# A change to a kernel

A Trainium2 kernel in raw Bass for eight cores. Each change is traced through the code before it is run; then its result is given, and at the end why.

## The inputs

From the reference program:

~~~python
D_MODEL = 1024
BATCH = 8
SEQ = 2048
DEPTH = 4
HEAD_DIM = 64
CONV_WIDTH = 3 * D_MODEL // 8
POOL_WIDTH = D_MODEL // 4
SGU_WIDTH = D_MODEL - CONV_WIDTH - POOL_WIDTH
CONV_HEADS = CONV_WIDTH // HEAD_DIM
SGU_HEADS = SGU_WIDTH // HEAD_DIM
POOL_WINDOWS = (2, 4, 8, 16)
POOL_GROUPS = len(POOL_WINDOWS)
POOL_GROUP_DIM = POOL_WIDTH // POOL_GROUPS
CONV_K = 3
CHUNK = 128
MIX_WIDTH = CONV_WIDTH + POOL_WIDTH + SGU_WIDTH
IN_WIDTH = 3 * CONV_WIDTH + POOL_WIDTH + 2 * SGU_WIDTH
D_FF = -(-8 * D_MODEL // (3 * 256)) * 256
ALPHA = float((2 * DEPTH) ** 0.25)
BETA = float((8 * DEPTH) ** -0.25)
LN_EPS = 1e-5
kernel_name = "hybrid_conv_pool_sgu_deepnorm"
def setup_inputs(seed: int = 0) -> dict:
    key = jax.random.key(seed)
    ks = jax.random.split(key, 16)
    f32 = jnp.float32
    nrm = lambda k, shape: jax.random.normal(k, shape, dtype=f32)
    x = nrm(ks[0], (BATCH, SEQ, D_MODEL))
    w_in = nrm(ks[1], (DEPTH, D_MODEL, IN_WIDTH)) * D_MODEL ** -0.5
    w_conv = nrm(ks[2], (DEPTH, CONV_K, CONV_WIDTH)) * CONV_K ** -0.5
    w_pool = nrm(ks[3], (DEPTH, POOL_GROUPS, POOL_GROUP_DIM, POOL_GROUP_DIM)) * POOL_GROUP_DIM ** -0.5
    pool_scale = 1.0 + 0.1 * nrm(ks[4], (DEPTH, POOL_WIDTH))
    sgu_ln_g = 1.0 + 0.1 * nrm(ks[5], (DEPTH, SGU_WIDTH))
    w_spatial = nrm(ks[6], (DEPTH, SGU_HEADS, CHUNK, CHUNK)) * CHUNK ** -0.5
    b_spatial = 1.0 + 0.1 * nrm(ks[7], (DEPTH, SGU_HEADS, CHUNK))
    w_o = nrm(ks[8], (DEPTH, MIX_WIDTH, D_MODEL)) * (MIX_WIDTH ** -0.5) * BETA
    ln1_g = 1.0 + 0.1 * nrm(ks[9], (DEPTH, D_MODEL))
    ln1_b = 0.02 * nrm(ks[10], (DEPTH, D_MODEL))
    w_gate_up = nrm(ks[11], (DEPTH, D_MODEL, 2 * D_FF)) * D_MODEL ** -0.5
    w_down = nrm(ks[12], (DEPTH, D_FF, D_MODEL)) * (D_FF ** -0.5) * BETA
    ln2_g = 1.0 + 0.1 * nrm(ks[13], (DEPTH, D_MODEL))
    ln2_b = 0.02 * nrm(ks[14], (DEPTH, D_MODEL))
    return {"x": x, "w_in": w_in, "w_conv": w_conv, "w_pool": w_pool,
            "pool_scale": pool_scale, "sgu_ln_g": sgu_ln_g, "w_spatial": w_spatial,
            "b_spatial": b_spatial, "w_o": w_o, "ln1_g": ln1_g, "ln1_b": ln1_b,
            "w_gate_up": w_gate_up, "w_down": w_down, "ln2_g": ln2_g, "ln2_b": ln2_b}
~~~

## The kernel

This version passes the check below. Parts that the changes do not touch are left out, as marked.

~~~python
import numpy as np
import concourse.bass as bass
import concourse.mybir as mybir
from concourse.bass_utils import run_bass_kernel_spmd
from contextlib import ExitStack
F32 = mybir.dt.float32
BF16 = mybir.dt.bfloat16
AF = mybir.ActivationFunctionType
ALU = mybir.AluOpType
AX = mybir.AxisListType.X
DEPTH = 4
D = 1024
SEQ = 2048
NT = 16
NG = 4
C0 = 384
PW = 256
SW = 384
DFF = 2816
NFF = DFF // 128
ALPHA = float((2 * DEPTH) ** 0.25)
EPS = 1e-5
POOL_WINDOWS = (2, 4, 8, 16)
SLABS = ((0, 12), (12, 10))
SLOTS = 8
LOADS = 77
CHUNKS = (("p", 0), ("p", 1), ("xa", 0), ("gc", 0), ("gb", 0), ("xa", 1), ("gc", 1), ("gb", 1),
          ("xa", 2), ("gc", 2), ("gb", 2), ("u", 0), ("u", 1), ("u", 2))
CHUNK_AT = {c: (q // 2, q % 2) for q, c in enumerate(CHUNKS)}
CHUNK_COL = {"xa": 0, "gb": C0, "gc": 2 * C0, "p": 3 * C0, "u": 3 * C0 + PW}
V_COL = 3 * C0 + PW + SW
# ... lines 32 to 45 left out
def vtile(l, i):
    return 16 * l + i
def pair(l, n, c):
    return 2 * (4 * l + n) + c
def triple(l, n, j):
    return 3 * (4 * l + n) + j
def unit(l, n, u):
    return 5 * (4 * l + n) + u
def otile(l, i, nh):
    return 96 * l + 2 * i + nh
def dtile(l, h, s, i, nh):
    return 96 * l + 32 + 16 * (2 * h + s) + 2 * i + nh
def norm(l, w, i):
    return 32 * l + 16 * w + i
def group(l, h, m):
    return 22 * (2 * l + h) + m
def gload(h, m):
    return 11 + 33 * h + m + (6 if m >= 12 else 0)
def dload(h, s, q):
    return 11 + 33 * h + (12, 28)[s] + q
def build_program():
    nc = bass.Bass("TRN2", target_bir_lowering=False, dynamic_dma_scratch_size=4096)
    dr = lambda name, shape, dt=F32, kind="ExternalInput": nc.dram_tensor(name, shape, dt, kind=kind)
# ... lines 69 to 87 left out
    with ExitStack() as es:
        sb = lambda n, s, d=F32: es.enter_context(nc.sbuf_tensor(n, s, d))
        sem = lambda n: es.enter_context(nc.semaphore(n))
        X = sb("X", [128, NT, D])
        XT = sb("XT", [128, 8, SEQ], BF16)
        BIG = sb("BIG", [128, 8 * SEQ], BF16)
        W = [sb(f"W{r}", [128, 2048], BF16) for r in range(SLOTS)]
        VW = sb("VW", [128, 3, 1536], BF16)
        GBUF = sb("GBUF", [128, D])
        BBUF = sb("BBUF", [128, D])
        ident_b = sb("ident_b", [128, 128], BF16)
        maskT = sb("maskT", [128, 128])
        WMT = sb("WMT", [128, 6, 128], BF16)
        BT = sb("BT", [128, 3, 128])
        GSG = [sb(f"GSG{p}", [128, 3]) for p in range(2)]
        WC = [sb(f"WC{p}", [128, 3, 3]) for p in range(2)]
        PSC = [sb(f"PSC{p}", [128, 2]) for p in range(2)]
        WPBD = [sb(f"WPBD{p}", [128, 2, 128], BF16) for p in range(2)]
        PINV = sb("PINV", [128, 2, 16])
        PINVW = sb("PINVW", [128, 2])
        FLAG = sb("FLAG", [128, 1])
        CNH = sb("CNH", [128, 8])
        CEPS = sb("CEPS", [128, 8])
        HALO = sb("HALO", [128, 5, 16])
        VN = [sb(f"VN{p}", [128, SW], BF16) for p in range(5)]
        XB = [sb(f"XB{p}", [128, D], BF16) for p in range(2)]
        SQ = sb("SQ", [128, D], BF16)
        VR = sb("VR", [128, 4 * SW])
        TR = sb("TR", [128, 6 * 528])
        ER = sb("ER", [128, 3 * 512])
        SM = [sb(f"SM{p}", [128, 8, 6]) for p in range(6)]
        MV = sb("MV", [128, 32, 6])
        PS = [es.enter_context(nc.psum_tensor(f"P{b}", [128, 512], F32)) for b in range(8)]
        VB = [VR[:, SW * p:SW * (p + 1)] for p in range(4)]
        TB = [TR[:, 528 * p:528 * (p + 1)] for p in range(6)]
        EB = [ER[:, 512 * p:512 * (p + 1)] for p in range(3)]
        MIX = BIG[:].rearrange("p (k t) -> p k t", t=SEQ)
        ACT_ = BIG[:, 0:12 * 1024].rearrange("p (k t) -> p k t", t=1024)
        SPARE = [BIG[:, 12 * 1024 + 1024 * q:12 * 1024 + 1024 * (q + 1)].bitcast(F32) for q in range(4)]
        FU = [VR[:, 0:512], VR[:, 512:1024]]
        FV = [VR[:, 1024:1536], EB[0]]
        FW = [EB[1], EB[2]]
        FG = [SPARE[0], SPARE[1]]
        BX = TR[:, 0:3072].bitcast(BF16).rearrange("p (j k t) -> p j k t", j=3, t=512)
        d_x = [sem(f"d_x{i}") for i in range(NT)]
        d_id, d_const, d_par, d_wsp, d_gb, d_wp, d_out = (sem(n) for n in ("d_id", "d_const", "d_par", "d_wsp", "d_gb", "d_wp", "d_out"))
        d_w = [sem(f"d_w{r}") for r in range(SLOTS)]
        d_v = [sem(f"d_v{r}") for r in range(2)]
        d_xt = [sem(f"d_xt{r}") for r in range(2)]
        m_v, m_p, m_po, m_xa, m_gc, m_gb, m_u, m_sg, m_out, m_tr, m_fu, m_fv, m_fx, m_fy, m_fv2, m_fx2, m_fu2 = (
            sem(n) for n in ("m_v", "m_p", "m_po", "m_xa", "m_gc", "m_gb", "m_u", "m_sg", "m_out", "m_tr",
                             "m_fu", "m_fv", "m_fx", "m_fy", "m_fv2", "m_fx2", "m_fu2"))
        a_vg, a_vq, a_p, a_po, a_xa, a_tb, a_u, a_sq, a_cast, a_xt, a_fu, a_fv, a_fw, a_g1, a_g2 = (
            sem(n) for n in ("a_vg", "a_vq", "a_p", "a_po", "a_xa", "a_tb", "a_u", "a_sq", "a_cast", "a_xt", "a_fu", "a_fv", "a_fw", "a_g1", "a_g2"))
        (v_id, v_cast0, v_sum, v_mean, v_m2, v_var, v_vn, v_pch, v_pd, v_z, v_y, v_conv, v_sga, v_sg, v_wmt, v_res, v_nm, v_ve, v_gam, v_beta,
         v_wsum, v_bsum, v_c21, v_c12, v_c11, v_t22, v_wread, v_bread) = (
            sem(n) for n in ("v_id", "v_cast0", "v_sum", "v_mean", "v_m2", "v_var", "v_vn", "v_pch", "v_pd", "v_z", "v_y", "v_conv", "v_sga", "v_sg",
                             "v_wmt", "v_res", "v_nm", "v_ve", "v_gam", "v_beta", "v_wsum", "v_bsum", "v_c21", "v_c12", "v_c11", "v_t22", "v_wread", "v_bread"))
        g_init, g_veps, g_vpow, g_vsub, g_halo, g_keep, g_padd, g_lpow, g_c22, g_o1, g_o2 = (
            sem(n) for n in ("g_init", "g_veps", "g_vpow", "g_vsub", "g_halo", "g_keep", "g_padd", "g_lpow", "g_c22", "g_o1", "g_o2"))
        where = {}
        def slot(l, pos):
            return (LOADS * l + pos) % SLOTS
        def loaded(l, pos):
            return 16 * ((LOADS * l + pos) // SLOTS + 1)
        def used_up(k):
            l, pos = divmod(k, LOADS)
            if pos < 7:
                c, j = CHUNKS[2 * pos + 1]
                if c == "p":
                    return m_p, pair(l, 3, j) + 1
                return {"xa": m_xa, "gc": m_gc, "gb": m_gb, "u": m_u}[c], triple(l, 3, j) + 1
            if pos < 11:
                return m_out, otile(l, 15, 1) + 1
            h, p = divmod(pos - 11, 33)
            if p < 12:
                return m_fu2, group(l, h, p) + 1
            if p < 18:
                return m_out, dtile(l, h, 0, 7, 1) + 1
            if p < 28:
                return m_fu2, group(l, h, p - 6) + 1
            return m_out, dtile(l, h, 1, 7, 1) + 1
        def tset(l, n, u):
            s = 3 * (unit(l, n, u) % 2)
            return TB[s], TB[s + 1], TB[s + 2]
        def set_free(l, n, u):
            k = unit(l, n, u) - 2
            if k < 0:
                return None
            g, q = divmod(k, 5)
            return (m_po, 2 * g + q + 1) if q < 2 else (v_conv, 3 * g + q - 2 + 1)
        v3 = lambda h: h.rearrange("p (h d) -> p h d", d=64)
        def tensor_program(e):
            freed = []
            def bank(key, done, value):
                k = len(freed)
                if k >= 8:
                    e.wait_ge(*freed[k - 8])
                freed.append((done, value))
                where[key] = k % 8
                return PS[k % 8]
            def transposes(q):
                e.wait_ge(v_cast0, q + 1)
                o = bank(("t", q), a_xt, q + 1)[:].bitcast(BF16).rearrange("p (k t) -> p k t", t=128)
                for k in range(8):
                    r = e.transpose(o[:, k, :], XB[q % 2][:, k * 128:(k + 1) * 128], ident_b[:])
                r.then_inc(m_tr, 1)
# ... lines 195 to 207 left out
            def chunk(l, n, c, j, signal, done, value):
                pos, half = CHUNK_AT[(c, j)]
                if n == 0 and half == 0:
                    e.wait_ge(d_w[slot(l, pos)], loaded(l, pos))
                o = bank((c, l, n, j), done, value)
                w = W[slot(l, pos)][:].rearrange("p (h kc n) -> p h kc n", h=2, n=128)
                for k in range(8):
                    r = e.matmul(o[:], lhsT=w[:, half, k, :], rhs=XT[:, k, n * 512:(n + 1) * 512], start=(k == 0), stop=(k == 7))
                r.then_inc(signal, 1)
            def pool_out(l, n, c):
                if n == 0 and c == 0:
                    e.wait_ge(d_wp, 64 * (l + 1))
                e.wait_ge(v_pd, pair(l, n, c) + 1)
                z, ta, tb = tset(l, n, c)
                o = bank(("po", l, n, c), a_po, pair(l, n, c) + 1)
                e.matmul(o[:], lhsT=WPBD[l % 2][:, c, :], rhs=ta.bitcast(BF16)[:, 0:512], start=True, stop=True).then_inc(m_po, 1)
            def spatial(l, n, j):
                if j == 0:
                    e.wait_ge(v_vn, vtile(l, 4 * n + 3) + 1)
                    if n == 0:
                        e.wait_ge(v_wmt, 2 * (l + 1))
                o = bank(("sg", l, n, j), v_sg, triple(l, n, j) + 1)
                for t in range(4):
                    vn = VN[vtile(l, 4 * n + t) % 5]
                    for h in range(2):
                        r = e.matmul(o[64 * h:64 * h + 64, t * 128:(t + 1) * 128], lhsT=vn[:, (2 * j + h) * 64:(2 * j + h + 1) * 64], rhs=WMT[:, 2 * j + h, :],
                                     start=True, stop=True)
                r.then_inc(m_sg, 1)
            def out_tile(l, i, nh):
# ... lines 237 to 244 left out
                k0 = otile(l, i, nh)
                o = bank(("o", k0), v_res, k0 + 1)
                for k in range(8):
                    w = W[slot(l, 7 + k // 2)][:].rearrange("p (kc n) -> p kc n", n=D)
                    r = e.matmul(o[:], lhsT=MIX[:, k, i * 128:(i + 1) * 128], rhs=w[:, k % 2, nh * 512:(nh + 1) * 512], start=(k == 0), stop=(k == 7))
                r.then_inc(m_out, 1)
            def gate_up(l, h, m):
                g = group(l, h, m)
                c0 = 1024 * h
                w = W[slot(l, gload(h, m))][:].rearrange("p (b k n) -> p b k n", b=4, n=128)
                s = VW[:, g % 3, :].rearrange("p (b k n) -> p b k n", b=3, n=128)
                e.wait_ge(v_wsum, g + 1)
                if m == 0:
                    e.wait_ge(v_bsum, 2 * (2 * l + h) + 2)
                def product(o, lhs, rhs, first, signal):
                    for k in range(4):
                        r = e.matmul(o[:], lhsT=lhs[:, k, :], rhs=rhs(k), start=(first and k == 0), stop=(k == 3), skip_group_check=not first)
                    r.then_inc(signal, 1)
                ou = bank(("fu", g), v_t22, g + 1)
                product(ou, s[:, 1], lambda k: XT[:, k, c0:c0 + 512], True, m_fu)
                ov = bank(("fv", g), a_fw, g + 1)
                product(ov, s[:, 2], lambda k: XT[:, 4 + k, c0 + 512:c0 + 1024], True, m_fv)
                ox = bank(("fx", g), a_g1, g + 1)
                product(ox, w[:, 3], lambda k: XT[:, 4 + k, c0:c0 + 512], True, m_fx)
                oy = bank(("fy", g), v_c12, g + 1)
                product(oy, w[:, 0], lambda k: XT[:, k, c0 + 512:c0 + 1024], True, m_fy)
                e.wait_ge(a_fv, g + 1)
                product(ov, s[:, 0], lambda k: BX[:, 0, k, :], False, m_fv2)
                e.wait_ge(v_c21, g + 1)
                product(ox, w[:, 1], lambda k: BX[:, 2, k, :], False, m_fx2)
                e.wait_ge(a_fu, g + 1)
                product(ou, w[:, 2], lambda k: BX[:, 1, k, :], False, m_fu2)
            def down(l, h, s):
                m0, nk = SLABS[s]
                for q in range(nk // 2):
                    e.wait_ge(d_w[slot(l, dload(h, s, q))], loaded(l, dload(h, s, q)))
                ws = [W[slot(l, dload(h, s, q))][:].rearrange("p (kc n) -> p kc n", n=D) for q in range(nk // 2)]
                def products(o, i, nh, ks):
                    for k in ks:
                        r = e.matmul(o[:], lhsT=ACT_[:, k, i * 128:(i + 1) * 128], rhs=ws[k // 2][:, k % 2, nh * 512:(nh + 1) * 512], start=(k == 0), stop=(k == nk - 1))
                    return r
                e.wait_ge(g_o2, group(l, h, m0 + nk - 2) + 1)
                first = [bank(("o", dtile(l, h, s, 0, nh)), v_res, dtile(l, h, s, 0, nh) + 1) for nh in range(2)]
                for nh in range(2):
                    products(first[nh], 0, nh, range(nk - 1))
                e.wait_ge(g_o1, group(l, h, m0 + nk - 1) + 1)
                e.wait_ge(g_o2, group(l, h, m0 + nk - 1) + 1)
                for nh in range(2):
                    products(first[nh], 0, nh, (nk - 1,)).then_inc(m_out, 1)
                for i in range(1, 8):
                    for nh in range(2):
                        o = bank(("o", dtile(l, h, s, i, nh)), v_res, dtile(l, h, s, i, nh) + 1)
                        products(o, i, nh, range(nk)).then_inc(m_out, 1)
            e.wait_ge(v_id, 1)
            for q in range(4):
                transposes(q)
            for l in range(DEPTH):
                for n in range(NG):
                    first = l == 0 and n < NG - 1
                    for t in range(4):
                        value_tile(l, 4 * n + t)
                    if l > 0:
                        e.wait_ge(d_xt[0], 16 * (norm(l - 1, 1, 4 * n + 2) // 2 + 1))
                    chunk(l, n, "p", 0, m_p, a_p, pair(l, n, 0) + 1)
# ... lines 309 to 325 left out
                for h in range(2):
                    for s, (m0, nm) in enumerate(SLABS):
                        for m in range(m0, m0 + nm):
                            gate_up(l, h, m)
                        down(l, h, s)
        def scalar_program(e):
            def evict(q):
                e.wait_ge(m_tr, q + 1)
                p = PS[where[("t", q)]][:].bitcast(BF16).rearrange("p (k t) -> p k t", t=128)
                e.activation(out=XT[:, :, q * 128:(q + 1) * 128], in_=p, func=AF.Copy).then_inc(a_xt, 1)
            def value_gelu(l, i):
                k = vtile(l, i)
                e.wait_ge(m_v, k + 1)
                if k >= 4:
                    e.wait_ge(v_vn, k - 4 + 1)
                p = PS[where[("v", k)]]
                e.activation(out=VB[k % 4], in_=p[:, 0:SW], func=AF.Gelu).then_inc(a_vg, 1)
                e.wait_ge(a_vg, k + 1)
                e.activation(out=p[:, 0:SW], in_=VB[k % 4], func=AF.Square).then_inc(a_vq, 1)
            def pool_in(l, n, c):
                e.wait_ge(m_p, pair(l, n, c) + 1)
                e.wait_ge(g_halo, unit(l, n, c) + 1)
                z, ta, tb = tset(l, n, c)
                e.activation(out=z[:, 16:528], in_=PS[where[("p", l, n, c)]][:], func=AF.Copy).then_inc(a_p, 1)
            def pool_out(l, n, c):
                e.wait_ge(m_po, pair(l, n, c) + 1)
                e.activation(out=MIX[:, 3 + c, n * 512:(n + 1) * 512], in_=PS[where[("po", l, n, c)]][:], func=AF.Identity,
                             scale=PSC[l % 2][:, c:c + 1]).then_inc(a_po, 1)
            def conv_xa(l, n, j):
                e.wait_ge(m_xa, triple(l, n, j) + 1)
                e.wait_ge(g_halo, unit(l, n, 2 + j) + 1)
                z, ta, tb = tset(l, n, 2 + j)
                e.activation(out=ta[:, 0:512], in_=PS[where[("xa", l, n, j)]][:], func=AF.Copy).then_inc(a_xa, 1)
            def conv_tap(l, n, j):
                e.wait_ge(v_z, triple(l, n, j) + 1)
                z, ta, tb = tset(l, n, 2 + j)
                e.activation(out=tb[:, 0:512], in_=z[:, 16:528], func=AF.Copy, scale=WC[l % 2][:, j, 2:3]).then_inc(a_tb, 1)
            def gate_gelu(l, n, j):
                k = triple(l, n, j)
                e.wait_ge(m_u, k + 1)
                if k >= 3:
                    e.wait_ge(v_sg, k - 3 + 1)
                e.activation(out=EB[j], in_=PS[where[("u", l, n, j)]][:], func=AF.Gelu).then_inc(a_u, 1)
            def squares(l, w, i):
                k = norm(l, w, i)
                e.wait_ge(v_nm, k + 1)
                e.activation(out=SQ[:], in_=X[:, i, :], func=AF.Square, bias=MV[:, k % 32, 2:3], accum_out=MV[:, k % 32, 3:4]).then_inc(a_sq, 1)
            def cast(l, w, i):
                k = norm(l, w, i)
                if l == DEPTH - 1 and w == 1:
                    return
                e.wait_ge(v_beta, k + 1)
                if k >= 2:
                    e.wait_ge(d_xt[k % 2], 16 * (k // 2))
                else:
                    e.wait_ge(m_tr, 16)
                e.activation(out=XB[k % 2][:], in_=X[:, i, :], func=AF.Copy).then_inc(a_cast, 1)
            def copy_u(g):
                e.wait_ge(m_fu, g + 1)
                if g >= 2:
                    e.wait_ge(g_o1, g - 2 + 1)
                e.activation(out=FU[g % 2], in_=PS[where[("fu", g)]][:], func=AF.Copy).then_inc(a_fu, 1)
            def copy_v(g):
                e.wait_ge(m_fv, g + 1)
                if g >= 2:
                    e.wait_ge(g_o2, g - 2 + 1)
                e.activation(out=FV[g % 2], in_=PS[where[("fv", g)]][:], func=AF.Copy).then_inc(a_fv, 1)
            def copy_w(g):
                e.wait_ge(m_fv2, g + 1)
                e.activation(out=FW[g % 2], in_=PS[where[("fv", g)]][:], func=AF.Copy).then_inc(a_fw, 1)
            def silu_1(g):
                e.wait_ge(v_c11, g + 1)
                e.activation(out=FG[g % 2], in_=PS[where[("fx", g)]][:], func=AF.Silu).then_inc(a_g1, 1)
            def silu_2(g):
                e.wait_ge(g_c22, g + 1)
                e.activation(out=FV[g % 2], in_=FV[g % 2], func=AF.Silu).then_inc(a_g2, 1)
            for q in range(4):
                evict(q)
            for l in range(DEPTH):
                e.wait_ge(d_par, 144 * (l + 1))
                for n in range(NG):
                    first = l == 0 and n < NG - 1
                    for t in range(4):
                        if n == 0 and l > 0 and t < 3:
                            cast(l - 1, 1, 13 + t)
                        value_gelu(l, 4 * n + t)
                    pool_in(l, n, 0)
                    pool_in(l, n, 1)
                    if first:
                        evict(4 * n + 4)
                    for j in range(3):
# ... lines 417 to 428 left out
                for h in range(2):
                    for s, (m0, nm) in enumerate(SLABS):
                        for m in range(m0, m0 + nm):
                            g = group(l, h, m)
                            copy_u(g)
                            copy_v(g)
                            if m > m0:
                                silu_2(g - 1)
                            copy_w(g)
# ... lines 438 to 447 left out
        def vector_program(e):
            chain = [0]
            def value_stats(l, i):
# ... lines 451 to 453 left out
                e.tensor_reduce(out=r(0), in_=v3(VB[k % 4]), axis=AX, op=ALU.add).then_inc(v_sum, 1)
                e.tensor_reduce(out=r(1), in_=v3(PS[where[("v", k)]][:, 0:SW]), axis=AX, op=ALU.add).then_inc(v_sum, 1)
                e.wait_ge(v_sum, 2 * k + 1)
                e.tensor_scalar(out=r(2), in0=r(0), scalar1=1.0 / 64, scalar2=None, op0=ALU.mult).then_inc(v_mean, 1)
                e.wait_ge(v_mean, k + 1)
                e.tensor_tensor(out=r(3), in0=r(2), in1=r(2), op=ALU.mult).then_inc(v_m2, 1)
                e.wait_ge(v_m2, k + 1)
                e.wait_ge(v_sum, 2 * k + 2)
                e.scalar_tensor_tensor(out=r(4), in0=r(1), scalar=1.0 / 64, in1=r(3), op0=ALU.mult, op1=ALU.subtract).then_inc(v_var, 1)
            def value_norm(l, i):
                k = vtile(l, i)
                e.wait_ge(g_vsub, k + 1)
                e.wait_ge(g_vpow, k + 1)
                if k >= 5:
                    e.wait_ge(m_sg, 3 * ((k - 5) // 4) + 3)
                e.tensor_tensor(out=v3(VN[k % 5][:]), in0=v3(VB[k % 4]), in1=SM[k % 6][:, 6, :].unsqueeze(2).to_broadcast([128, 6, 64]), op=ALU.mult).then_inc(v_vn, 1)
            def follow(inst):
                chain[0] += 1
                inst.then_inc(v_pch, 1)
            def pooling(l, n, c):
                z, ta, tb = tset(l, n, c)
                e.wait_ge(g_padd, pair(l, n, c) + 1)
                sh, st = (2, 3) if c == 0 else (8, 15)
                if c == 1:
# ... lines 478 to 490 left out
            def conv_z(l, n, j):
                k = triple(l, n, j)
                z, ta, tb = tset(l, n, 2 + j)
                e.wait_ge(m_gc, k + 1)
                e.wait_ge(a_xa, k + 1)
                e.tensor_tensor(out=z[:, 16:528], in0=PS[where[("gc", l, n, j)]][:], in1=ta[:, 0:512], op=ALU.mult).then_inc(v_z, 1)
            def conv_taps(l, n, j):
                k = triple(l, n, j)
                z, ta, tb = tset(l, n, 2 + j)
                e.wait_ge(a_tb, k + 1)
                e.scalar_tensor_tensor(out=tb[:, 0:512], in0=z[:, 15:527], scalar=WC[l % 2][:, j, 1:2], in1=tb[:, 0:512], op0=ALU.mult, op1=ALU.add).then_inc(v_y, 1)
                e.wait_ge(v_y, 2 * k + 1)
                e.scalar_tensor_tensor(out=tb[:, 0:512], in0=z[:, 14:526], scalar=WC[l % 2][:, j, 0:1], in1=tb[:, 0:512], op0=ALU.mult, op1=ALU.add).then_inc(v_y, 1)
            def conv_out(l, n, j):
                k = triple(l, n, j)
                z, ta, tb = tset(l, n, 2 + j)
                e.wait_ge(m_gb, k + 1)
                e.wait_ge(v_y, 2 * k + 2)
                e.tensor_tensor(out=MIX[:, j, n * 512:(n + 1) * 512], in0=PS[where[("gb", l, n, j)]][:], in1=tb[:, 0:512], op=ALU.mult).then_inc(v_conv, 1)
            def spatial_bias(l, n, j):
                k = triple(l, n, j)
                m = PS[where[("sg", l, n, j)]][:].rearrange("p (a t) -> p a t", t=128)
                e.wait_ge(m_sg, k + 1)
                e.scalar_tensor_tensor(out=m, in0=m, scalar=GSG[l % 2][:, j:j + 1], in1=BT[:, j, :].unsqueeze(1).to_broadcast([128, 4, 128]),
                                       op0=ALU.mult, op1=ALU.add).then_inc(v_sga, 1)
            def spatial_gate(l, n, j):
                k = triple(l, n, j)
                e.wait_ge(v_sga, k + 1)
                e.wait_ge(a_u, k + 1)
                e.tensor_tensor(out=MIX[:, 5 + j, n * 512:(n + 1) * 512], in0=PS[where[("sg", l, n, j)]][:], in1=EB[j], op=ALU.mult).then_inc(v_sg, 1)
            def spatial_weights(l):
                e.wait_ge(d_wsp, 32 * (l + 1))
                if l > 0:
                    e.wait_ge(m_sg, triple(l - 1, 3, 2) + 1)
                for k in range(2):
                    e.tensor_tensor(out=WMT[:, 3 * k:3 * k + 3, :], in0=SPARE[2 + k][:, 0:384].rearrange("p (h t) -> p h t", t=128),
                                    in1=maskT[:].unsqueeze(1).to_broadcast([128, 3, 128]), op=ALU.mult).then_inc(v_wmt, 1)
            def residual(k, i, nh, alpha, kn):
                xs = X[:, i, nh * 512:(nh + 1) * 512]
                e.wait_ge(m_out, k + 1)
                e.scalar_tensor_tensor(out=xs, in0=xs, scalar=alpha, in1=PS[where[("o", k)]][:], op0=ALU.mult, op1=ALU.add,
                                       accum_out=None if kn is None else MV[:, kn % 32, nh:nh + 1]).then_inc(v_res, 1)
            def mean(l, w, i):
                k = norm(l, w, i)
                last = otile(l, i, 1) if w == 0 else dtile(l, i // 8, 1, i % 8, 1)
                e.wait_ge(v_res, last + 1)
                mv = MV[:, k % 32, :]
                e.tensor_scalar(out=mv[:, 2:3], in0=mv[:, 0:1], scalar1=mv[:, 1:2], scalar2=-1.0 / D, op0=ALU.add, op1=ALU.mult).then_inc(v_nm, 1)
            def variance(l, w, i):
                k = norm(l, w, i)
                mv = MV[:, k % 32, :]
                e.wait_ge(a_sq, k + 1)
                e.tensor_scalar(out=mv[:, 4:5], in0=mv[:, 3:4], scalar1=1.0 / D, scalar2=EPS, op0=ALU.mult, op1=ALU.add).then_inc(v_ve, 1)
            def gamma(l, w, i):
                k = norm(l, w, i)
                if i == 0:
                    e.wait_ge(d_gb, 32 * (2 * l + w + 1))
                e.wait_ge(a_sq, k + 1)
                e.scalar_tensor_tensor(out=X[:, i, :], in0=X[:, i, :], scalar=MV[:, k % 32, 2:3], in1=GBUF[:], op0=ALU.add, op1=ALU.mult).then_inc(v_gam, 1)
            def beta(l, w, i):
                k = norm(l, w, i)
                e.wait_ge(v_gam, k + 1)
                e.wait_ge(g_lpow, k + 1)
                e.scalar_tensor_tensor(out=X[:, i, :], in0=X[:, i, :], scalar=MV[:, k % 32, 5:6], in1=BBUF[:], op0=ALU.mult, op1=ALU.add).then_inc(v_beta, 1)
            def token_sums(l, h, c):
                at = 1024 * h + 256 * c
# ... lines 557 to 559 left out
                if l + h > 0:
                    e.wait_ge(m_fu2, group(l, h, 0))
                cols = slice(256 * c, 256 * c + 256)
                n1 = XT[:, :, at:at + 256].rearrange("p (b k) t -> p b k t", b=2)
                n2 = XT[:, :, at + 512:at + 768].rearrange("p (b k) t -> p b k t", b=2)
                e.scalar_tensor_tensor(out=BX[:, 0, :, cols], in0=n1[:, 0], scalar=-1.0, in1=n2[:, 1], op0=ALU.mult, op1=ALU.subtract).then_inc(v_bread, 1)
                e.tensor_tensor(out=BX[:, 1:3, :, cols], in0=n1, in1=n2, op=ALU.add).then_inc(v_bread, 1)
                e.wait_ge(v_bread, 2 * (2 * (2 * l + h) + c) + 2)
                b12_b21 = [[8 * SEQ, 128], [4 * SEQ - 512, 2], [SEQ, 4], [1, 256]]
                b22_b11 = [[8 * SEQ, 128], [-4 * SEQ - 512, 2], [SEQ, 4], [1, 256]]
                e.tensor_tensor(out=bass.AP(XT, at + 512, b12_b21), in0=bass.AP(XT, at + 512, b12_b21), in1=bass.AP(XT, 4 * SEQ + at + 512, b22_b11),
                                op=ALU.subtract).then_inc(v_bsum, 1)
            def weight_sums_1(l, h, m):
                g = group(l, h, m)
                pos = gload(h, m)
                w = W[slot(l, pos)]
                e.wait_ge(d_w[slot(l, pos)], loaded(l, pos))
                if g >= 3:
                    e.wait_ge(m_fu2, g - 3 + 1)
                b = w[:].rearrange("p (b n) -> p b n", n=512)
                s = VW[:, g % 3, :].rearrange("p (b n) -> p b n", n=512)
                e.tensor_tensor(out=s[:, 0:2, :], in0=bass.AP(w, 0, [[2048, 128], [1024, 2], [1, 512]]), in1=b[:, 3, :].unsqueeze(1).to_broadcast([128, 2, 512]), op=ALU.add).then_inc(v_wread, 1)
                e.tensor_tensor(out=s[:, 2, :], in0=b[:, 0, :], in1=b[:, 1, :], op=ALU.add).then_inc(v_wread, 1)
            def weight_sums_2(l, h, m):
                e.wait_ge(v_wread, 2 * group(l, h, m) + 2)
                w = W[slot(l, gload(h, m))]
                e.tensor_tensor(out=bass.AP(w, 512, [[2048, 128], [512, 2], [1, 512]]), in0=bass.AP(w, 512, [[2048, 128], [-512, 2], [1, 512]]),
                                in1=bass.AP(w, 1536, [[2048, 128], [-512, 2], [1, 512]]), op=ALU.subtract).then_inc(v_wsum, 1)
            def sum_21(g):
                e.wait_ge(m_fx, g + 1)
                e.wait_ge(a_fu, g + 1)
                e.tensor_tensor(out=FU[g % 2], in0=PS[where[("fx", g)]][:], in1=FU[g % 2], op=ALU.add).then_inc(v_c21, 1)
            def sum_12(g):
                e.wait_ge(m_fy, g + 1)
                e.wait_ge(a_fv, g + 1)
                e.tensor_tensor(out=FV[g % 2], in0=PS[where[("fy", g)]][:], in1=FV[g % 2], op=ALU.add).then_inc(v_c12, 1)
            def sum_11(g):
                e.wait_ge(m_fx2, g + 1)
                e.wait_ge(a_fw, g + 1)
                e.tensor_tensor(out=PS[where[("fx", g)]][:], in0=PS[where[("fx", g)]][:], in1=FW[g % 2], op=ALU.subtract).then_inc(v_c11, 1)
            def part_22(g):
                e.wait_ge(m_fu2, g + 1)
                e.wait_ge(v_c11, g + 1)
                e.tensor_tensor(out=FW[g % 2], in0=FW[g % 2], in1=PS[where[("fu", g)]][:], op=ALU.add).then_inc(v_t22, 1)
            def cast_in(i):
                e.wait_ge(d_x[i], 16)
                if i >= 2:
                    e.wait_ge(m_tr, i - 2 + 1)
                e.tensor_copy(out=XB[i % 2][:], in_=X[:, i, :]).then_inc(v_cast0, 1)
            e.wait_ge(d_id, 16)
            e.tensor_copy(out=ident_b[:], in_=VB[0][:, 0:128]).then_inc(v_id, 1)
            for i in range(4):
                cast_in(i)
            e.wait_ge(d_const, 64)
            spatial_weights(0)
            for l in range(DEPTH):
                e.wait_ge(d_par, 144 * (l + 1))
                for n in range(NG):
                    first = l == 0 and n < NG - 1
                    for t in range(4):
                        if n == 0 and l > 0 and t < 2:
                            if t == 0:
                                variance(l - 1, 1, 15)
# ... lines 623 to 659 left out
                        variance(l, 0, i - 1)
                    if i < NT:
                        mean(l, 0, i)
                    if 1 <= i < 9:
                        gamma(l, 0, i - 1)
                    if 2 <= i < 10:
                        beta(l, 0, i - 2)
                    if i in (11, 12):
                        weight_sums_1(l, 0, i - 11)
                        weight_sums_2(l, 0, i - 11)
                    if i in (13, 14):
                        token_sums(l, 0, i - 13)
                for h in range(2):
                    for s, (m0, nm) in enumerate(SLABS):
                        for m in range(m0, m0 + nm):
                            g = group(l, h, m)
                            sum_21(g)
                            sum_12(g)
                            if m + 2 < m0 + nm:
                                weight_sums_1(l, h, m + 2)
                                weight_sums_2(l, h, m + 2)
                            sum_11(g)
                            part_22(g)
                        if h == 0 and s == 0 and l + 1 < DEPTH:
                            spatial_weights(l + 1)
                        for i in range(8):
                            t = 8 * h + i
                            if s == 0:
                                gamma(l, h, i + (0 if h else 8))
                                residual(dtile(l, h, 0, i, 0), t, 0, ALPHA, None)
                                beta(l, h, i + (0 if h else 8))
                                residual(dtile(l, h, 0, i, 1), t, 1, ALPHA, None)
                            else:
                                residual(dtile(l, h, 1, i, 0), t, 0, 1.0, norm(l, 1, t))
                                residual(dtile(l, h, 1, i, 1), t, 1, 1.0, norm(l, 1, t))
                                if i >= 1:
                                    variance(l, 1, t - 1)
                                mean(l, 1, t)
                                if h == 0 and i in (3, 4):
                                    token_sums(l, 1, i - 3)
                                if h == 1 and i >= 1:
                                    gamma(l, 1, t - 1)
# ... lines 702 to 716 left out
        def gpsimd_program(e):
# ... lines 718 to 733 left out
            def value_weights(l):
                if l > 0:
                    e.wait_ge(m_fu2, group(l - 1, 1, 21) + 1)
                for q in range(2):
                    e.dma_start(out=VW[:, q, :], in_=w_v_d[l, q]).then_inc(d_v[q], 16)
            def pool_weights(l):
                for c in range(2):
                    for h in range(2):
                        e.dma_start(out=WPBD[l % 2][h * 64:(h + 1) * 64, c, h * 64:(h + 1) * 64], in_=w_pool_d[l, 2 * c + h]).then_inc(d_wp, 16)
            def value_sub(l, i):
                k = vtile(l, i)
                e.wait_ge(v_mean, k + 1)
                e.tensor_tensor(out=v3(VB[k % 4]), in0=v3(VB[k % 4]), in1=SM[k % 6][:, 2, :].unsqueeze(2).to_broadcast([128, 6, 64]),
                                op=ALU.subtract).then_inc(g_vsub, 1)
            def value_rstd(l, i):
                k = vtile(l, i)
                r = lambda q: SM[k % 6][:, q, :]
                e.wait_ge(v_var, k + 1)
                e.tensor_tensor(out=r(5), in0=r(4), in1=CEPS[:, 0:6], op=ALU.add).then_inc(g_veps, 1)
                e.wait_ge(g_veps, k + 1)
                e.tensor_tensor(out=r(6), in0=r(5), in1=CNH[:, 0:6], op=ALU.pow).then_inc(g_vpow, 1)
            def halo(l, n, u):
                z, ta, tb = tset(l, n, u)
                free = set_free(l, n, u)
                if free is not None:
                    e.wait_ge(*free)
                if n == 0 and u == 0 and l > 0:
                    e.wait_ge(m_fu2, group(l - 1, 1, 21) + 1)
                if n == 0:
                    e.memset(z[:, 0:16], 0.0).then_inc(g_halo, 1)
                else:
                    e.wait_ge(g_keep, (3 * l + n - 1) * 5 + u + 1)
                    e.tensor_copy(out=z[:, 0:16], in_=HALO[:, u, :]).then_inc(g_halo, 1)
            def keep(l, n, u):
                if n < NG - 1:
                    z, ta, tb = tset(l, n, u)
                    if u < 2:
                        e.wait_ge(a_p, pair(l, n, u) + 1)
                    else:
                        e.wait_ge(v_z, triple(l, n, u - 2) + 1)
                    e.tensor_copy(out=HALO[:, u, :], in_=z[:, 512:528]).then_inc(g_keep, 1)
            def pool_add(l, n, c):
                z, ta, tb = tset(l, n, c)
                e.wait_ge(a_p, pair(l, n, c) + 1)
                e.wait_ge(g_halo, unit(l, n, c) + 1)
                e.tensor_tensor(out=ta[:, 1:528], in0=z[:, 1:528], in1=z[:, 0:527], op=ALU.add).then_inc(g_padd, 1)
            def rstd(l, w, i):
                k = norm(l, w, i)
                e.wait_ge(v_ve, k + 1)
                e.tensor_tensor(out=MV[:, k % 32, 5:6], in0=MV[:, k % 32, 4:5], in1=CNH[:, 0:1], op=ALU.pow).then_inc(g_lpow, 1)
            def gated(l, h, m):
                g = group(l, h, m)
                ml = m - 12 if m >= 12 else m
                e.wait_ge(v_t22, g + 1)
                e.wait_ge(v_c12, g + 1)
                e.tensor_tensor(out=FW[g % 2], in0=FV[g % 2], in1=FW[g % 2], op=ALU.subtract).then_inc(g_c22, 1)
                e.wait_ge(a_g1, g + 1)
                e.wait_ge(v_c21, g + 1)
                e.tensor_tensor(out=ACT_[:, ml, 0:512], in0=FG[g % 2], in1=FU[g % 2], op=ALU.mult).then_inc(g_o1, 1)
                e.wait_ge(a_g2, g + 1)
                e.wait_ge(g_c22, g + 1)
                e.tensor_tensor(out=ACT_[:, ml, 512:1024], in0=FV[g % 2], in1=FW[g % 2], op=ALU.mult).then_inc(g_o2, 1)
            e.memset(CEPS[:], EPS).then_inc(g_init, 1)
            e.memset(CNH[:], -0.5).then_inc(g_init, 1)
            for p in range(2):
                e.memset(WPBD[p][:], 0.0).then_inc(g_init, 1)
            value_weights(0)
            loads_to(8)
            e.wait_ge(g_init, 4)
            pool_weights(0)
            for l in range(DEPTH):
                base = LOADS * l
                for n in range(NG):
                    for t in range(4):
                        if n == 0 and l > 0 and t == 0:
                            rstd(l - 1, 1, 15)
                        value_sub(l, 4 * n + t)
# ... lines 811 to 851 left out
        def sync_program(e):
            def norm_params(l, w):
                for buf, name in ((GBUF, f"ln{w + 1}_g"), (BBUF, f"ln{w + 1}_b")):
                    e.dma_start(out=buf[:], in_=bass.AP(ln_h[name], l * D, [[0, 128], [1, D]])).then_inc(d_gb, 16)
            def mixer_params(l):
                p = l % 2
                for k in range(2):
                    e.dma_start(out=SPARE[2 + k][:, 0:384].rearrange("p (h t) -> p h t", t=128), in_=w_spT_d[l][:, 3 * k:3 * k + 3, :]).then_inc(d_wsp, 16)
                for j in range(3):
                    for h in range(2):
                        e.dma_start(out=BT[64 * h:64 * h + 64, j, :], in_=bass.AP(b_sp_h, l * 768 + (2 * j + h) * 128, [[0, 64], [1, 128]])).then_inc(d_par, 16)
                e.dma_start(out=GSG[p][:], in_=sgu_gT_d[l]).then_inc(d_par, 16)
                e.dma_start(out=WC[p][:], in_=w_convT_d[l]).then_inc(d_par, 16)
                e.dma_start(out=PSC[p][:], in_=pscale_d[l]).then_inc(d_par, 16)
            def transpose(l, w, i):
                k = norm(l, w, i)
                e.wait_ge(a_cast, k + 1)
                if w == 1:
                    e.wait_ge(m_fu2, group(l, i // 8, 21) + 1)
                else:
                    e.wait_ge(m_u, triple(l, 3, 2) + 1)
                e.dma_start_transpose(out=XT[:, :, i * 128:(i + 1) * 128], in_=XB[k % 2][:]).then_inc(d_xt[k % 2], 16)
# ... lines 874 to 883 left out
            for l in range(DEPTH):
                for i in range(NT):
                    transpose(l, 0, i)
                    if i == 7 and l + 1 < DEPTH:
                        e.wait_ge(m_out, otile(l, 15, 1) + 1)
                        mixer_params(l + 1)
                e.wait_ge(v_beta, norm(l, 0, 15) + 1)
                norm_params(l, 1)
                if l + 1 < DEPTH:
# ... lines 893 to 895 left out
            for i in range(NT):
                e.wait_ge(v_beta, norm(DEPTH - 1, 1, i) + 1)
                e.dma_start(out=out_d[i * 128:(i + 1) * 128, :], in_=X[:, i, :]).then_inc(d_out, 16)
            e.wait_ge(d_out, 16 * NT)
# ... lines 900 to 932 left out
_NC_CACHE = {}
def kernel(**inputs):
    key = "full"
    if key not in _NC_CACHE:
        _NC_CACHE[key] = build_program()
    nc = _NC_CACHE[key]
    in_maps = [_host_inputs(inputs, b) for b in range(8)]
    res = run_bass_kernel_spmd(nc, in_maps, core_ids=list(range(8)))
    out = np.stack([np.asarray(r["out"], dtype=np.float32) for r in res.results], axis=0)
    return out
~~~

## The check

Each version is built for the chip and then run in the instruction-level simulator with its race detector on. The run must end, and the outputs must be finite and agree with the reference within bounds. A version can fail by a data race, a semaphore race, a deadlock, NaN or inf, wrong values, a read of memory that it has not written, or a refusal by the build. The simulator fills memory that was never written with NaN and refuses most reads of bytes that still belong to an earlier tile. The race detector takes semaphore waits and drains, with what follows from them, as order. Queue order serves between TensorE's matmuls and transposes, except in the row-tile case below; on another engine it does not order a compute instruction's write after an earlier compute instruction's read, whatever the distance. It also counts as data races, when nothing orders them, two engines on one PSUM bank and 32-partition quadrant, reads included; two matmuls from different row tiles of one tiling mode into one bank and quadrant; and two Pool instructions in which different Q7 cores both read or both write the same 16 partitions, the cores being counted from each operand's start partition. A wait on an engine's compute instruction covers its earlier compute instructions. Most reads of SBUF or PSUM bytes last written under another tensor's name are refused, padding included.

## Change 1, to the kernel above

~~~diff
--- before.py
+++ after.py
@@ -127,7 +127,6 @@
         FU = [VR[:, 0:512], VR[:, 512:1024]]
         FV = [VR[:, 1024:1536], EB[0]]
         FW = [EB[1], EB[2]]
-        FG = [SPARE[0], SPARE[1]]
         BX = TR[:, 0:3072].bitcast(BF16).rearrange("p (j k t) -> p j k t", j=3, t=512)
         d_x = [sem(f"d_x{i}") for i in range(NT)]
         d_id, d_const, d_par, d_wsp, d_gb, d_wp, d_out = (sem(n) for n in ("d_id", "d_const", "d_par", "d_wsp", "d_gb", "d_wp", "d_out"))
@@ -140,11 +139,11 @@
         a_vg, a_vq, a_p, a_po, a_xa, a_tb, a_u, a_sq, a_cast, a_xt, a_fu, a_fv, a_fw, a_g1, a_g2 = (
             sem(n) for n in ("a_vg", "a_vq", "a_p", "a_po", "a_xa", "a_tb", "a_u", "a_sq", "a_cast", "a_xt", "a_fu", "a_fv", "a_fw", "a_g1", "a_g2"))
         (v_id, v_cast0, v_sum, v_mean, v_m2, v_var, v_vn, v_pch, v_pd, v_z, v_y, v_conv, v_sga, v_sg, v_wmt, v_res, v_nm, v_ve, v_gam, v_beta,
-         v_wsum, v_bsum, v_c21, v_c12, v_c11, v_t22, v_wread, v_bread) = (
+         v_wsum, v_bsum, v_c21, v_c12, v_c11, v_t22, v_wread, v_bread, v_o1) = (
             sem(n) for n in ("v_id", "v_cast0", "v_sum", "v_mean", "v_m2", "v_var", "v_vn", "v_pch", "v_pd", "v_z", "v_y", "v_conv", "v_sga", "v_sg",
-                             "v_wmt", "v_res", "v_nm", "v_ve", "v_gam", "v_beta", "v_wsum", "v_bsum", "v_c21", "v_c12", "v_c11", "v_t22", "v_wread", "v_bread"))
-        g_init, g_veps, g_vpow, g_vsub, g_halo, g_keep, g_padd, g_lpow, g_c22, g_o1, g_o2 = (
-            sem(n) for n in ("g_init", "g_veps", "g_vpow", "g_vsub", "g_halo", "g_keep", "g_padd", "g_lpow", "g_c22", "g_o1", "g_o2"))
+                             "v_wmt", "v_res", "v_nm", "v_ve", "v_gam", "v_beta", "v_wsum", "v_bsum", "v_c21", "v_c12", "v_c11", "v_t22", "v_wread", "v_bread", "v_o1"))
+        g_init, g_veps, g_vpow, g_vsub, g_halo, g_keep, g_padd, g_lpow, g_c22, g_o2 = (
+            sem(n) for n in ("g_init", "g_veps", "g_vpow", "g_vsub", "g_halo", "g_keep", "g_padd", "g_lpow", "g_c22", "g_o2"))
         where = {}
         def slot(l, pos):
             return (LOADS * l + pos) % SLOTS
@@ -264,7 +263,7 @@
                 product(ou, s[:, 1], lambda k: XT[:, k, c0:c0 + 512], True, m_fu)
                 ov = bank(("fv", g), a_fw, g + 1)
                 product(ov, s[:, 2], lambda k: XT[:, 4 + k, c0 + 512:c0 + 1024], True, m_fv)
-                ox = bank(("fx", g), a_g1, g + 1)
+                ox = bank(("fx", g), v_o1, g + 1)
                 product(ox, w[:, 3], lambda k: XT[:, 4 + k, c0:c0 + 512], True, m_fx)
                 oy = bank(("fy", g), v_c12, g + 1)
                 product(oy, w[:, 0], lambda k: XT[:, k, c0 + 512:c0 + 1024], True, m_fy)
@@ -283,11 +282,12 @@
                     for k in ks:
                         r = e.matmul(o[:], lhsT=ACT_[:, k, i * 128:(i + 1) * 128], rhs=ws[k // 2][:, k % 2, nh * 512:(nh + 1) * 512], start=(k == 0), stop=(k == nk - 1))
                     return r
+                e.wait_ge(v_o1, group(l, h, m0 + nk - 2) + 1)
                 e.wait_ge(g_o2, group(l, h, m0 + nk - 2) + 1)
                 first = [bank(("o", dtile(l, h, s, 0, nh)), v_res, dtile(l, h, s, 0, nh) + 1) for nh in range(2)]
                 for nh in range(2):
                     products(first[nh], 0, nh, range(nk - 1))
-                e.wait_ge(g_o1, group(l, h, m0 + nk - 1) + 1)
+                e.wait_ge(v_o1, group(l, h, m0 + nk - 1) + 1)
                 e.wait_ge(g_o2, group(l, h, m0 + nk - 1) + 1)
                 for nh in range(2):
                     products(first[nh], 0, nh, (nk - 1,)).then_inc(m_out, 1)
@@ -383,7 +383,7 @@
             def copy_u(g):
                 e.wait_ge(m_fu, g + 1)
                 if g >= 2:
-                    e.wait_ge(g_o1, g - 2 + 1)
+                    e.wait_ge(v_o1, g - 2 + 1)
                 e.activation(out=FU[g % 2], in_=PS[where[("fu", g)]][:], func=AF.Copy).then_inc(a_fu, 1)
             def copy_v(g):
                 e.wait_ge(m_fv, g + 1)
@@ -395,7 +395,7 @@
                 e.activation(out=FW[g % 2], in_=PS[where[("fv", g)]][:], func=AF.Copy).then_inc(a_fw, 1)
             def silu_1(g):
                 e.wait_ge(v_c11, g + 1)
-                e.activation(out=FG[g % 2], in_=PS[where[("fx", g)]][:], func=AF.Silu).then_inc(a_g1, 1)
+                e.activation(out=PS[where[("fx", g)]][:], in_=PS[where[("fx", g)]][:], func=AF.Silu).then_inc(a_g1, 1)
             def silu_2(g):
                 e.wait_ge(g_c22, g + 1)
                 e.activation(out=FV[g % 2], in_=FV[g % 2], func=AF.Silu).then_inc(a_g2, 1)
@@ -601,6 +601,10 @@
                 e.wait_ge(m_fu2, g + 1)
                 e.wait_ge(v_c11, g + 1)
                 e.tensor_tensor(out=FW[g % 2], in0=FW[g % 2], in1=PS[where[("fu", g)]][:], op=ALU.add).then_inc(v_t22, 1)
+            def product_1(l, h, m):
+                g = group(l, h, m)
+                e.wait_ge(a_g1, g + 1)
+                e.tensor_tensor(out=ACT_[:, m - 12 if m >= 12 else m, 0:512], in0=PS[where[("fx", g)]][:], in1=FU[g % 2], op=ALU.mult).then_inc(v_o1, 1)
             def cast_in(i):
                 e.wait_ge(d_x[i], 16)
                 if i >= 2:
@@ -675,11 +679,14 @@
                             g = group(l, h, m)
                             sum_21(g)
                             sum_12(g)
+                            if m > m0:
+                                product_1(l, h, m - 1)
                             if m + 2 < m0 + nm:
                                 weight_sums_1(l, h, m + 2)
                                 weight_sums_2(l, h, m + 2)
                             sum_11(g)
                             part_22(g)
+                        product_1(l, h, m0 + nm - 1)
                         if h == 0 and s == 0 and l + 1 < DEPTH:
                             spatial_weights(l + 1)
                         for i in range(8):
@@ -787,9 +794,6 @@
                 e.wait_ge(v_t22, g + 1)
                 e.wait_ge(v_c12, g + 1)
                 e.tensor_tensor(out=FW[g % 2], in0=FV[g % 2], in1=FW[g % 2], op=ALU.subtract).then_inc(g_c22, 1)
-                e.wait_ge(a_g1, g + 1)
-                e.wait_ge(v_c21, g + 1)
-                e.tensor_tensor(out=ACT_[:, ml, 0:512], in0=FG[g % 2], in1=FU[g % 2], op=ALU.mult).then_inc(g_o1, 1)
                 e.wait_ge(a_g2, g + 1)
                 e.wait_ge(g_c22, g + 1)
                 e.tensor_tensor(out=ACT_[:, ml, 512:1024], in0=FV[g % 2], in1=FW[g % 2], op=ALU.mult).then_inc(g_o2, 1)
~~~

### Trace

1. The hunks, in order.
 - `FG = [SPARE[0], SPARE[1]]` goes; these were fp32 views of BIG columns 12288 to 14335.
 - Semaphores: `v_o1` added, `g_o1` removed; the count is unchanged.
 - `gate_up`: bank `("fx", g)` is now freed by `v_o1`, not `a_g1`.
 - `down`: a `v_o1` wait is added before the first nk-1 products; the last `g_o1` wait becomes `v_o1`.
 - `copy_u`: the wait for FU becomes `v_o1`.
 - `silu_1`: the output is now the fx PSUM bank itself.
 - New `product_1` on Vector: reads the fx bank and `FU[g % 2]`, writes `ACT_[:, ml, 0:512]`.
 - Vector loop: `product_1(l, h, m - 1)` after `sum_12(g)`, and one for the last group after the loop.
 - `gated`: the Pool product and its waits on `a_g1` and `v_c21` go.

2. Names. The printed code has no remaining use of `FG` or `g_o1`. `where[("fx", g)]` is filled by `gate_up` and is already read by `sum_21` and `sum_11` on Vector. In `product_1`, `ml` is computed inline; m=12 gives 0, m=21 gives 9. The unprinted parts cannot be checked for stray uses.

3. Legality. `product_1` has `in0` in PSUM and `in1=FU[g % 2]` in SBUF, one PSUM tensor input; the Trainium skill (PSUM) warns that a second PSUM input reads as zeros, which is not met here. The output is bf16 in SBUF. `silu_1` writes fp32 to PSUM, 512 columns, a 4-byte dtype at the bank's start, which that page allows ScalarE. Input and output coincide element by element, as in `silu_2`. No Pool instruction touches PSUM.

4. fx bank, accesses of one group g. PE writes it (`m_fx`), `sum_21` reads it after `e.wait_ge(m_fx, g + 1)`, PE accumulates after `e.wait_ge(v_c21, g + 1)`, `sum_11` rewrites it after `m_fx2`, `silu_1` rewrites it after `e.wait_ge(v_c11, g + 1)`, and `product_1` reads it after `e.wait_ge(a_g1, g + 1)`. Is any pair of engines unordered on this bank? Each handover has a completion wait, so none is.

5. fx bank reuse. A group takes four banks (fu, fv, fx, fy), so inside a slab fx(g+2) is 8 allocations after fx(g). The freed entry makes PE wait for `v_o1 >= g+1`, hence after `product_1(g)`, which itself is after `silu_1(g)`. Example: fx(2) waits for `v_o1 >= 1`. Across a slab, the last two groups hold the previous eight allocations; `down` takes fu(last-1) and fv(last-1) for tile 0, fx(last-1) at tile i=1, nh=0, and fx(last) at i=3, nh=0. Both fx entries have `v_o1` waits, and PE has already waited for the last `v_o1` before i=1. No collision follows.

6. Does `product_1(g)` read FU too early? `sum_21(g)` writes `FU[g % 2]` on the same Vector queue; the Trainium skill (VectorE) says its DRAIN does not make a same-engine read-after-write safe. `product_1` prints only the `a_g1` wait. That increment comes from `silu_1(g)`, which waited on `v_c11`, incremented by `sum_11(g)`, later on Vector than `sum_21(g)`. A wait on an engine's compute instruction covers its earlier compute instructions. A second path also exists: `sum_11` waits `m_fx2`, whose matmuls waited `v_c21`. The read is ordered.

7. Overwriting FU. `copy_u(g)` for g>=2 waits `v_o1 >= g-1`, that is `product_1(g-2)` complete, the last reader of that half. `sum_21(g+2)` then writes it on Vector after `a_fu`, so the Vector write after its own earlier read of `product_1(g)` is ordered through `v_o1` and `a_fu`. FU aliases VR, so the next layer's `value_gelu` writes the same columns: it waits `m_v`, and PE reaches those matmuls only after `down(l, 1, 1)` waited `v_o1` for group 21. VR is safe there too.

8. ACT_ writes. Could Vector overwrite a slice that the previous `down` still reads? At slab 1, m=12 writes ml=0. `product_1` waits `a_g1`, which follows `sum_11(g)`'s wait on `m_fx2(g)`, a PE instruction after the whole preceding `down`. At h=0, s=0 the same chain puts the write after the `out_tile` matmuls that read MIX in the same bytes. The earlier Vector write to ml=0 is ordered through PE's `v_o1` wait in that `down`. Pool writes columns 512:1024 of the slice and Vector 0:512, so they are disjoint. ml is at most 11, ending at column 12288, below every SPARE view.

9. ACT_ reads. The first part of `down` reads k up to nk-2, both halves. Before the change, `g_o2` covered the first half as an earlier Pool instruction; now it does not. Is the first half still covered? The added line `e.wait_ge(v_o1, group(l, h, m0 + nk - 2) + 1)` supplies it. For s=0 that is index 10, for s=1 index 20; the final pair of waits covers 11 and 21. All twelve or ten slices have been written.

10. Pool without the removed waits. `g_c22` still waits `v_t22` and `v_c12`. The second product waits `a_g2` and `g_c22`. Its ACT_ write after old reads follows from `v_t22`, since `part_22` waited `m_fu2(g)` on PE, after the preceding `down`. FW is rewritten by `copy_w(g+2)` on ScalarE, after `copy_v(g+2)` waited `g_o2 >= g+1`. No Pool access relied on `v_c21`, which guarded FU only. Later Pool writes into VB wait `v_mean`, and `halo` waits `m_fu2`; neither used the removed waits.

11. Deadlock, first trips. g=0: `sum_21(0)`, `sum_12(0)`, no product, weight sums for 2, `sum_11(0)`, `part_22(0)`. g=1: PE runs `gate_up(1)` without needing `v_o1` in layer 0's own first groups beyond older bank releases; `copy_u(1)` needs none. Vector runs `sum_21(1)`, `sum_12(1)`, then `product_1(0)`, needing `silu_1(0)`, which needs `v_c11 >= 1`, already issued. g=2: fx(2) and `copy_u(2)` need `v_o1 >= 1`, given in trip 1.

12. Middle and last trips. At trip g, Vector needs `silu_1(g-1)`; its exact position on ScalarE is in left-out lines. What the printed loop places near it is `copy_u(g)`, needing `product_1(g-2)` from trip g-1; `copy_v(g)`, needing `g_o2` of g-2; `silu_2(g-1)`, needing `g_c22` from Pool's `gated`, which waits for `v_t22` from `part_22(g-1)`, already issued in trip g-1; and `copy_w(g)`, needing `m_fv2(g)`. None needs `product_1(g-1)`, so either side of `copy_w(g)` closes without a cycle. Weight sums for g+2 now sit behind `product_1(g-1)`, but PE needs them only for `gate_up(g+2)`. After the loop `product_1(m0 + nm - 1)` precedes `residual`, which waits for `m_out`, so `down` receives its final `v_o1`. At the next layer's group 22, `copy_u` needs `v_o1 >= 43`, long reached.

13. Values and semaphores. `v_o1` is incremented once per group by Vector alone, in group order: slab loop m0..m0+nm-1, each exactly once, so 176 in all. The product is still silu of the fp32 sum times the fp32 FU, rounded to bf16. No value moves except that the silu result stays in PSUM.

14. Weighing. No fault was found on any printed line. The riskiest new access is Vector's read of the fx bank and of FU in `product_1`, closed by `e.wait_ge(a_g1, g + 1)` through `v_c11`; the reuse of that bank is closed by `bank(("fx", g), v_o1, g + 1)`. What remains open is the left-out placement of `silu_1`. The forecast is that the version passes.

Verdict before the run: it passes the check (chance of passing: 92 in 100).

### Result

The version passed the check.

## Why change 1 passed

A near version failed with a data race:

~~~text
RaceCondition: Single-core race (core 0)
READ(BIG) without proper synchronization with prior op WRITE(BIG) which is DVE instruction #394, but this READ is only synchronized with DVE instructions through #392.
Prior Instruction I-18739 : DVE TensorTensor out=[dt.bfloat16@BIG_set+10240:[[16384, 128], [1, 512]]] in=[dt.float32@P6_set:[[512, 128], [1, 512]], dt.float32@VR_set:[[1536, 128], [1, 512]]] op=AluOpType.mult  update:S[v_o1]++1
[cut]
~~~

From that version to this one:

~~~diff
--- before.py
+++ after.py
@@ -283,4 +283,5 @@
                         r = e.matmul(o[:], lhsT=ACT_[:, k, i * 128:(i + 1) * 128], rhs=ws[k // 2][:, k % 2, nh * 512:(nh + 1) * 512], start=(k == 0), stop=(k == nk - 1))
                     return r
+                e.wait_ge(v_o1, group(l, h, m0 + nk - 2) + 1)
                 e.wait_ge(g_o2, group(l, h, m0 + nk - 2) + 1)
                 first = [bank(("o", dtile(l, h, s, 0, nh)), v_res, dtile(l, h, s, 0, nh) + 1) for nh in range(2)]
~~~

The likeliest break is the first batch of `down`, which reads the activations of every group but the slab's last. In the old kernel `g_o1` and `g_o2` were both Pool increments, so `g_o2` for group `m0 + nk - 2` covered both halves: a wait on an engine's compute instruction covers its earlier compute instructions (the check's rule). The change moves the first half to Vector, and `g_o2` for a group does not cover that group's `product_1`. The added `e.wait_ge(v_o1, group(l, h, m0 + nk - 2) + 1)` closes that gap.

The near version lacks only this line. Its message blames a Vector multiply that increments `v_o1` and writes `BIG_set+10240`, which is 10 × 1024, slice 10, the last slice of the first batch when nk = 12. Vector's printed order in the slab's last trip is `sum_21`, `sum_12`, `product_1` of the group before. With `product_1` as #394, `sum_21` is #392, and TensorE's furthest-reaching Vector wait there, `v_c21` in `gate_up`, reaches just that; this numbering is likely, since the reading instruction is cut.

The later `v_o1` wait comes after the first batch, too late. The passing run shows the order complete for the detector; a chip run is not run.

The trace in hindsight. The forecast was right. Step 9 decided it: it saw that `g_o2` no longer covers the first half and named the added `v_o1` wait, with groups 10 and 20 of a half before the final 11 and 21.

Step 12 is false in "At the next layer's group 22": `group` gives 22·(2l+h)+m, so 22 opens the second half of layer 0, where `copy_u` needs `v_o1 >= 21`; the next layer opens at group 44, which needs the 43 quoted. The conclusion stands.

Step 9 is false in saying that the first part of `down` reads "both halves": its tiles have `i` = 0, so it reads only columns 0 to 127 of each slice, all in the half that `product_1` writes. The need for the `v_o1` wait stands.

Step 12 rested on left-out lines for the position of `silu_1`, and step 2 for stray uses of removed names; the pass settles both for the simulator.

To carry over. When one of two products moves from one engine to another, check each reader that waited only on the second product's semaphore: it had covered the first by engine order and now needs a wait that covers the first, directly or through the second product's engine, no later than the earliest read, unless its waits, that one included, already order that read.
